# A change to a kernel

A Trainium2 kernel in raw Bass. Each change is traced through the code before it is run; then its result is given, and at the end why.

## The inputs

From the reference program:

~~~python
D_MODEL = 1024
BATCH = 1
SEQ = 512
DEPTH = 2
N_MIXERS = 2
SSM_GROUP = 16
SSM_GROUPS = D_MODEL // SSM_GROUP
SSM_STATE = 64
CONV_WIDTH = 3
FFN_HIDDEN = ((8 * D_MODEL + 3 * 256 - 1) // (3 * 256)) * 256
N_SSM_LAYERS = (DEPTH + 1) // 2
N_CONV_LAYERS = DEPTH // 2
RMS_EPS = 1e-6
DT_MIN = 1e-3
DT_MAX = 1e-1
N_ATTN_LAYERS = (DEPTH + 1) // 2
N_HGRN_LAYERS = DEPTH // 2
ATTN_HEAD_DIM = 64
ATTN_HEADS = D_MODEL // ATTN_HEAD_DIM
DILATED_PATTERNS = ((128, 1), (512, 4), (2048, 16))
N_GROUPS = len(DILATED_PATTERNS)
ROPE_THETA = 10000.0
HGRN_EXPAND = 128
HGRN_HEADS = D_MODEL // HGRN_EXPAND
HGRN_DK = HGRN_EXPAND
HGRN_DV = D_MODEL // HGRN_HEADS
HGRN_CHUNK = 64
D_FF = 4 * D_MODEL
LN_EPS = 1e-5
DEEPNORM_ALPHA = (2 * DEPTH) ** 0.25
DEEPNORM_BETA = (8 * DEPTH) ** -0.25
F32 = jnp.float32
_drawn_inputs = setup_inputs
def setup_inputs(seed=0):
    out = dict(first_inputs(seed))
    for name, value in second_inputs(seed + 1).items():
        if name != "x":
            out[name + "_2"] = value
    return out
def setup_inputs(seed=0):
    import zlib
    import numpy as np
    out = dict(_drawn_inputs(seed))
    spreads = {}
    factors = {'norm1_g': 4.498,
     'norm2_g': 6.319,
     'b_ada': 2.91,
     'ssm_a_re': 64.0,
     'ssm_a_im': 47.384,
     'ssm_log_step': 55.64,
     'ssm_b_re': 64.0,
     'ssm_b_im': 64.0,
     'ssm_c_re': 64.0,
     'ssm_c_im': 64.0,
     'final_g': 2.819,
     'hgrn_norm_g_2': 24.077,
     'lb_logits_2': 8.0}
    for name, (base, spread) in spreads.items():
        noise = np.random.default_rng([zlib.crc32(name.encode()), seed]).standard_normal(out[name].shape)
        drawn = base * np.exp(spread * noise) if base else spread * noise
        out[name] = __import__('jax').numpy.asarray(drawn.astype(out[name].dtype))
    for name, factor in factors.items():
        out[name] = (out[name] * factor).astype(out[name].dtype)
    return out
~~~

## The kernel

This version passes the check below. Parts that the changes do not touch are left out, as marked.

~~~python
import math
from contextlib import ExitStack
import numpy as np
from concourse import mybir
from concourse.alu_op_type import AluOpType as ALU
F32 = mybir.dt.float32
F32R = mybir.dt.float32r
BF16 = mybir.dt.bfloat16
I32 = mybir.dt.int32
ACT = mybir.ActivationFunctionType
AX = mybir.AxisListType
P = 128
D = 1024
T = 512
KT = D // P
# ... lines 16 to 25 left out
P_SSM = 0
P_FFN_A = P_SSM + 4
P_CONV = P_FFN_A + 17
P_CONVO = P_CONV + 8
P_FFN_B = P_CONVO + 2
P_ATTN = P_FFN_B + 17
P_ATTNO = P_ATTN + 24
P_FFN_C = P_ATTNO + 2
P_HGRN = P_FFN_C + 16
P_HGRNO = P_HGRN + 8
P_FFN_D = P_HGRNO + 2
N_PAIRS = P_FFN_D + 16
def half_width(p):
    if P_CONV <= p < P_CONVO:
        return (4 * 384, 4 * 384)
    if P_ATTN <= p < P_ATTNO:
        return {0: (2048, 2048), 1: (1024, 1024), 2: (1536, 1536)}[(p - P_ATTN) % 3]
    if P_HGRN <= p < P_HGRNO:
# ... lines 44 to 47 left out
def build(nc, xT, xU, cT, adaw, bada, norms, s5a, s5bc, s5d, wstream, convw, lnp, hgn, lbl,
          rot, masks, hmask, consts, jsel, gsel, out):
    with ExitStack() as ctx:
        masks = masks.bitcast(BF16)
        def sem(name):
            return ctx.enter_context(nc.semaphore(name))
        def sb(name, shape, dt=F32, c=ctx):
            return c.enter_context(nc.sbuf_tensor(name, shape, dt))
        X = sb("X", [P, KT, T])
        Gh = sb("Gh", [P, KT, T], F32R)
        Gl = sb("Gl", [P, KT, T], F32R)
        raw = sb("raw", [P, 2, HALF])
        cst = sb("cst", [P, 3 * P + 4])
        ident, ones_d, ones_h = cst[:, 0:P], cst[:, P:2 * P], cst[:, 2 * P:3 * P]
# ... lines 62 to 71 left out
        sq = sb("sq", [P, 2, T])
        Rn = sb("Rn", [P, T])
        PS = ctx.enter_context(nc.psum_tensor("PS", [P, 8, 512], F32))
# ... lines 75 to 100 left out
        Kf = sb("Kf", [P, 8, P], c=s5)
        u_s = sb("u_s", [P, 2, T], c=s5)
        U_s = sb("U_s", [P, 2, 8, NC_S5], c=s5)
        rt = sb("rt", [P, 4, 4 * NC_S5], c=s5)
        ZZ = sb("ZZ", [P, 2, 4 * NC_S5], c=s5)
        WW = sb("WW", [P, 2, 4 * NC_S5], c=s5)
        Xin = sb("Xin", [P, 2, 4, NC_S5 + 1], c=s5)
        Yi = sb("Yi", [64, 8, 8, 16], c=s5)
        yv = sb("yv", [P, T], c=s5)
        yg = sb("yg", [P, T], c=s5)
        s5.close()
        Hh = sb("Hh", [P, KT, T], F32R)
        Hl = sb("Hl", [P, KT, T], F32R)
        Wh = sb("Wh", [P, 2, 2 * HALF], F32R)
        Wl = sb("Wl", [P, 2, 2 * HALF], F32R)
# ... lines 116 to 121 stand in the diff
        MK1 = sb("MK1", [P, 256], BF16, c=at)
        QK = sb("QK", [P, 6, T], c=at)
        V = sb("V", [P, 4, 3 * P], c=at)
        swp = mu
        Pr = nv[:, :, :].rearrange("p a t -> p (a t)")[:, 0:768]
        PT = nv[:, :, :].rearrange("p a t -> p (a t)")[:, 768:1536]
        sm = sb("sm", [P, 2, 4], c=at)
        at.close()
        hg = ExitStack()
        HM = sb("HM", [P, 4, P], c=hg)
        RST = sb("RST", [P, T], c=hg)
        HQ, HKD, HKE, HS0, HS1 = (sb(n, [P, T], c=hg) for n in ("HQ", "HKD", "HKE", "HS0", "HS1"))
        Hq = (HQ, sq[:, 1, :])
        Hkd = (HKD, tmp[:, 1, :])
        Hke = (HKE, tmp[:, 2, :])
        Hf = (HS1, nv[:, 0, :])
        Hb = (HS0, tmp[:, 0, :])
        Heb = (tmp[:, 3, :], nv[:, 2, :])
        Hemb = (mu, nv[:, 1, :])
        HkT = (HS0, mu)
        Ham = (HS1, tmp[:, 0, :])
        Hv = (nv[:, 0, :], nv[:, 2, :])
        Hln = (nv[:, 1, :], HS0)
# ... lines 145 to 154 left out
        consts_in = sem("consts_in")
        x_in = sem("x_in")
        xu_in = sem("xu_in")
        late_in = sem("late_in")
        raw_in = [sem("raw_in0"), sem("raw_in1")]
        ada_used = sem("ada_used")
        ada2_in = [sem("ada2_in0"), sem("ada2_in1")]
        ada2_used, c2_in, c2_act = sem("ada2_used"), sem("c2_in"), sem("c2_act")
        split_h = sem("split_h")
        split_l = sem("split_l")
        acc_ready = sem("acc_ready")
        free_act = sem("free_act")
        free_dve = sem("free_dve")
        out_done = sem("out_done")
        v_ord = sem("v_ord")
# ... lines 170 to 175 stand in the diff
        nm_v = sem("nm_v")
        nm_r0 = sem("nm_r0")
        nm_t = sem("nm_t")
        nm_h = sem("nm_h")
        nm_l = sem("nm_l")
        class Order:
            def __init__(self, eng, s):
                self.eng, self.s, self.n = eng, s, 0
            def step(self, ins):
                ins.then_inc(self.s, 1)
                self.n += 1
            def sync(self):
                self.eng.wait_ge(self.s, self.n)
            def link(self, ins):
                self.step(ins)
                self.sync()
        s5_s = {n: sem("s5_" + n) for n in (
            "fir", "mods", "cact", "ab", "sel", "rn", "ru", "abu", "tab", "e", "f", "tr", "ftc", "kx", "kf", "inc",
            "xin", "inter", "yi", "y", "yv", "g", "gh", "gl", "u", "prm_a", "prm_v")}
        lb_diff, lb_done = sem("lb_diff"), sem("lb_done")
        hid_t = sem("hid_t")
        hid_f = sem("hid_f")
        hid_h = sem("hid_h")
        hid_l = sem("hid_l")
        at_s = {n: sem("at_" + n) for n in ("swap", "swf", "qk", "v", "s", "max", "p", "pn", "pt", "ptc", "o", "otl")}
        hg_s = {n: sem("hg_" + n) for n in (
# ... lines 202 to 204 left out
            "ln",
# ... lines 206 to 213 left out
            "kt",
# ... lines 215 to 219 left out
            "sq",
# ... lines 221 to 228 left out
        HID = {"A": 0, "CV": 22, "B": 30, "C": 52, "D": 84}
        @block.sync
        def _(sp):
# ... lines 232 to 235 left out
            sp.dma_start(X[:, :, :], xT).then_inc(x_in, 16)
# ... lines 237 to 261 left out
            load_run(P_CONV, P_CONVO)
            load_run(P_CONVO, P_FFN_B)
# ... lines 264 to 266 left out
            sp.wait_ge(nm_x, 8 * 4)
# ... lines 268 to 272 left out
                for q in range(3):
                    load(P_ATTN + 3 + 3 * i + q, half_width(P_ATTN + q))
            load_run(P_ATTNO, P_HGRN)
            load(P_HGRN, half_width(P_HGRN))
            load(P_HGRN + 1, half_width(P_HGRN + 1))
            sp.wait_ge(nm_x, 8 * 6)
            for dst, src in ((HM[:, :, :], hmask[:, 0:4 * P].rearrange("p (r k) -> p r k", r=4)), (RST[:, :], hmask[:, 4 * P:4 * P + T])):
                sp.dma_start(dst, src).then_inc(late_in, 16)
            with sp.Fori(0, 3) as i:
                for q in range(2):
                    load(P_HGRN + 2 + 2 * i + q, half_width(P_HGRN + q))
            load_run(P_HGRNO, N_PAIRS)
            sp.wait_ge(nm_l, 8 * 8)
            sp.dma_start(out, X[:, :, :]).then_inc(out_done, 16)
            sp.wait_ge(out_done, 16)
# ... lines 288 to 302 stand in the diff
            last.then_inc(s5_s["sel"], 1)
            pe.wait_ge(s5_s["rn"], 1)
            rr = Rn[0:1, :].rearrange("p (c j) -> p j c", j=CL)
            for j in range(CL):
                last = mm(PS[:, 2, 0:NC_S5], JS[:, j, :], rr[:, j, :], start=j == 0, stop=j == CL - 1)
            last.then_inc(s5_s["ru"], 1)
            pe.wait_ge(s5_s["abu"], 1)
            def s5_lags(t):
                b = t % 2
                pe.wait_ge(s5_s["f"], t + 1)
                if t:
                    pe.wait_ge(s5_s["ftc"], t)
                for c in range(2):
                    for i in range(4):
                        last = nc.tensor.transpose(PS[:, 1 + c, i * P:(i + 1) * P], Ft[:, b, c, i, :, :].rearrange("p j h -> p (j h)"), ident)
# ... lines 318 to 321 left out
                for e in range(2):
                    r = slice(64 * e, 64 * e + 64)
                    for c in range(2):
                        last = mm(PS[r, 3, :], Bb[r, b, c, :], Et[r, b, c, 0:8, :, :].rearrange("p l i h -> p (l i h)"),
                                  start=c == 0, stop=c == 1)
                last.then_inc(s5_s["kx"], 1)
            def s5_increments(t):
# ... lines 329 to 333 left out
                for i in range(4):
                    for e in range(2):
                        for c in range(2):
                            last = mm(PS[64 * e:64 * e + 64, 4, c * 256 + i * 64:c * 256 + i * 64 + 64],
# ... lines 338 to 341 left out
            for t in range(KT):
# ... lines 343 to 348 left out
                for l in range(CL):
                    last = mm(yp[:, :, l:CL], Kf[:, l, :], uv[:, :, 0:CL - l], start=l == 0, stop=False, skip_group_check=True)
# ... lines 351 to 356 left out
                for g in range(8):
                    e, i = g // 4, g % 4
                    r = slice(64 * e, 64 * e + 64)
                    for c in range(2):
                        last = mm(PS[0:64, 5 + g // 4, (g % 4) * P:(g % 4) * P + P], Xin[r, c, i, 0:NC_S5],
                                  Et[r, b, c, 1:9, i, :], start=c == 0, stop=c == 1)
                last.then_inc(s5_s["inter"], 1)
                if t + 1 < KT:
                    s5_increments(t + 1)
                pe.wait_ge(s5_s["yi"], t + 1)
                for j in range(CL):
                    last = mm(yp[:, :, j], Yi[:, j, :, :].rearrange("p g h -> p (g h)"), ident[0:64, 0:64], start=False, stop=j == CL - 1, skip_group_check=True)
                last.then_inc(s5_s["y"], 1)
            def wait_pair(p):
                pe.wait_ge(split_l, 2 * p + 2)
# ... lines 372 to 378 stand in the diff
                    if ready is not None and m == 0:
                        ready(k)
                    c0 = (k // 4) * HALF + (k % 4) * w + m * P
                    o = PS[:, 4 * s + m, :]
                    mm(o, Wh[:, s, c0:c0 + P], xl[:, k, :], start=k == 0, stop=False)
                    mm(o, Wl[:, s, c0:c0 + P], xh[:, k, :], start=False, stop=False)
                    last = mm(o, Wh[:, s, c0:c0 + P], xh[:, k, :], start=False, stop=k == kt - 1)
                    if k == kt - 1:
                        last.then_inc(acc_ready, 1 if m < nt - 1 else 5 - nt)
                if by_k:
                    for k in range(lead):
                        for m in range(nt):
                            one(k, m)
                    for m in range(nt):
                        for k in range(lead, kt):
                            one(k, m)
                else:
# ... lines 396 to 403 stand in the diff
                return lambda k: pe.wait_ge(hid_l, first + k + 1)
            def swiglu(p0, n, name):
                h0 = HID[name]
                p, done = p0, 0
                for ci, tiles in enumerate(DFF_CHUNKS0):
                    for j in range(tiles // 2):
                        first = ci == 0 and j == 0
                        product(p, p % 2, KT, 4, Hh, Hl, by_k=first, ready=after_norm(n) if first else None)
# ... lines 412 to 418 stand in the diff
                    done += tiles
            def sq_relu(p0, n, name, ln):
                h0 = HID[name]
                for ci in range(4):
                    for j in range(4):
                        p = p0 + 4 * ci + j
                        first = ci == 0 and j == 0
# ... lines 426 to 454 stand in the diff
            pe.wait_ge(late_in, 16 * 9)
            for un in range(8):
                p = P_ATTN + 3 * un
                product(p, p % 2, KT, 4, Hh, Hl, by_k=un == 0, ready=after_norm(4) if un == 0 else None)
                if un:
                    pe.wait_ge(at_s["otl"], 2 * un)
                product(p + 1, (p + 1) % 2, KT, 2, Hh, Hl)
                p2 = p + 2
                s = p2 % 2
                wait_pair(p2)
                for r in range(4):
                    for perm, n0, n1 in ((False, 0, P), (True, P, 3 * P)):
                        for k in range(KT):
                            c0 = (k // 4) * HALF + (k % 4) * 384
                            o = PS[:, 4 * s + r, n0:n1]
                            mm(o, tokens(Hl, k, r, perm), Wh[:, s, c0 + n0:c0 + n1], start=k == 0, stop=False)
                            mm(o, tokens(Hh, k, r, perm), Wl[:, s, c0 + n0:c0 + n1], start=False, stop=False)
                            last = mm(o, tokens(Hh, k, r, perm), Wh[:, s, c0 + n0:c0 + n1], start=False, stop=k == KT - 1)
                    last.then_inc(acc_ready, 1)
                sb0, tb0 = 4 * (1 - s), 4 * s
                pe.wait_ge(free_act, p2)
                pe.wait_ge(free_dve, p2)
                pe.wait_ge(at_s["qk"], 6 * (un + 1))
                def scores(g):
# ... lines 479 to 486 left out
                    mm(PS[:, b, :], identb[:, :], MK0[:, r, :], start=True, stop=False)
                    mm(PS[:, b, :], q[0], QK[rows, 1, :], start=False, stop=True)
                    mm(PS[:, b + 1, 0:256], identb[:, :], MK1[:, :], start=True, stop=False, skip_group_check=True)
                    mm(PS[:, b + 1, 0:P], q[1], k[1], start=False, stop=False, skip_group_check=True)
                    mm(PS[:, b + 1, P:2 * P], q[2], k[2], start=False, stop=True, skip_group_check=True).then_inc(at_s["s"], 1)
                scores(0)
                def outputs(g):
# ... lines 494 to 496 left out
                    for j in range(6):
                        v = V[:, j, 64 * h:64 * h + 64] if j < 4 else V[:, r, (j - 3) * P + 64 * h:(j - 3) * P + 64 * h + 64]
                        last = mm(PS[64 * h:64 * h + 64, tb0 + 2 + h, r * P:(r + 1) * P], v, PT[:, j * P:(j + 1) * P], start=j == 0, stop=j == 5)
                    last.then_inc(at_s["o"], 1)
                for g in range(8):
                    if g < 7:
                        scores(g + 1)
                    if g:
                        outputs(g - 1)
                    tot = 8 * un + g
                    pe.wait_ge(at_s["pn"], tot + 1)
                    if g == 0:
                        pe.wait_ge(at_s["v"], un + 1)
                    if g == 0 and un:
                        pe.wait_ge(at_s["ptc"], tot)
                    for j in range(6):
                        last = nc.tensor.transpose(PS[:, tb0 + j // 4, (j % 4) * P:(j % 4) * P + P], Pr[:, j * P:(j + 1) * P], ident)
# ... lines 514 to 520 stand in the diff
                p = P_HGRN + 2 * un
                product(p, 0, KT, 4, Hh, Hl, by_k=un == 0, ready=after_norm(6) if un == 0 else None, lead=6)
                wait_pair(p + 1)
                for r in range(4):
                    for k in range(KT):
                        c0 = (k // 4) * HALF + (k % 4) * 256
                        o = PS[:, 4 + r, 0:256]
                        tk = slice(r * P, (r + 1) * P)
                        mm(o, Hl[:, k, tk], Wh[:, 1, c0:c0 + 256], start=k == 0, stop=False)
                        mm(o, Hh[:, k, tk], Wl[:, 1, c0:c0 + 256], start=False, stop=False)
                        last = mm(o, Hh[:, k, tk], Wh[:, 1, c0:c0 + 256], start=False, stop=k == KT - 1)
                    last.then_inc(acc_ready, 1)
                for h in range(2):
                    g = 2 * un + h
                    if h == 0:
# ... lines 536 to 540 left out
                    last.then_inc(hg_s["kt"], 1)
                    for r in range(4):
                        last = mm(PS[:, 4 * h, r * P:(r + 1) * P], Hkd[h][:, r * P:(r + 1) * P], Hq[h][:, r * P:(r + 1) * P], start=True, stop=True)
                    last.then_inc(hg_s["a"], 1)
                for h in range(2):
# ... lines 546 to 549 left out
                    for c in range(7):
                        rows = slice(64 * (c % 2), 64 * (c % 2) + 64)
                        last = mm(PS[:, 4 * h + 2 + c % 2, (c // 2) * P:(c // 2) * P + P], kT[rows, c // 2, :], vh[rows, c // 2, :], start=True, stop=True)
                    last.then_inc(hg_s["kv"], 1)
                for h in range(2):
                    g = 2 * un + h
                    vh = HV[:, :, h * P:(h + 1) * P]
                    pe.wait_ge(hg_s["am"], g + 1)
                    pe.wait_ge(hg_s["st"], g + 1)
                    am = Ham[h][:, :].rearrange("p (r i) -> p r i", r=4)
                    for r in range(4):
                        mm(PS[:, 4 * h, r * P:(r + 1) * P], vh[:, r, :], am[:, r, :], start=True, stop=False, skip_group_check=True)
                        for c in (2 * r, 2 * r + 1):
                            if c:
                                last = mm(PS[:, 4 * h, c * 64:c * 64 + 64], SS[:, c - 1, :], Hq[h][:, c * 64:c * 64 + 64],
                                          start=False, stop=c % 2 == 1, skip_group_check=True)
                    last.then_inc(hg_s["o"], 1)
                    if h == 0:
                        pe.wait_ge(hg_s["sq"], g + 1)
                        mm(PS[:, 1, :], ones_h, sq[:, 0, :], start=True, stop=True).then_inc(hg_s["ms"], 1)
# ... lines 570 to 588 stand in the diff
                A(Rn[:, :], nv[:, 1, :], ACT.Exp, scale=-0.5).then_inc(nm_r0, 1)
            def split(p, widths):
                s = p % 2
                for h in range(2):
                    act.wait_ge(raw_in[h], 16 * (N_ADA // 2 + p + 1))
                    if h == 0 and p >= 2:
                        act.wait_ge(acc_ready, 4 * (p - 1))
                    nc.scalar.copy(Wh[:, s, h * HALF:h * HALF + widths[h]], raw[:, h, 0:widths[h]]).then_inc(split_h, 1)
            def ahead(p):
                if p + 1 < N_PAIRS:
                    split(p + 1, half_width(p + 1))
            def norm(n, shift=None):
                squares(n)
                if n == 2:
                    act.wait_ge(s5_s["mods"], 2)
                rsqrt_estimate(n)
                for k in range(KT):
                    act.wait_ge(nm_t, 8 * (n - 1) + k + 1)
                    if shift is None:
                        nc.scalar.copy(Hh[:, k, :], X[:, k, :]).then_inc(nm_h, 1)
                    else:
                        A(Hh[:, k, :], tmp[:, k % 4, :], ACT.Identity, bias=shift(k)).then_inc(nm_h, 1)
            act.wait_ge(consts_in, 160)
            A(c_act[:, :], c_act[:, :], ACT.Silu).then_inc(s5_s["cact"], 1)
            act.wait_ge(s5_s["prm_v"], 1)
            A(prm[:, 10, :], prm[:, 9, :], ACT.Sin).then_inc(s5_s["prm_a"], 1)
            A(prm[:, 11, :], prm[:, 9, :], ACT.Sin, scale=0.5).then_inc(s5_s["prm_a"], 1)
            act.wait_ge(x_in, 16)
            squares(0)
            act.wait_ge(nm_v, 1)
            o.link(A(yv[:, :], yg[:, :], ACT.Ln))
            A(u_s[:, 0, :], yv[:, :], ACT.Exp, scale=-0.5).then_inc(nm_r0, 1)
# ... lines 621 to 626 left out
            for t in range(KT):
                if t + 1 < KT:
                    s5_ft(t + 1)
                act.wait_ge(s5_s["inter"], t + 1)
                if t:
                    act.wait_ge(s5_s["y"], t)
                nc.scalar.copy(Yi[:, :, :, :].rearrange("p j g h -> p g j h"),
                               PS[0:64, 5:7, :].rearrange("p b (g j h) -> p (b g) j h", g=4, j=8)).then_inc(s5_s["yi"], 1)
                act.wait_ge(s5_s["yv"], t + 1)
                if t:
                    act.wait_ge(s5_s["gl"], t)
                o.link(A(yg[:, :], yv[:, :], ACT.Gelu_apprx_tanh))
                nc.scalar.copy(Gh[:, t, :], yg[:, :]).then_inc(s5_s["gh"], 1)
            act.wait_ge(s5_s["gl"], KT)
            act.wait_ge(s5_s["y"], KT)
            act.wait_ge(s5_s["mods"], 1)
            split(0, half_width(0))
            for j in range(4):
                p = P_SSM + j
                ahead(p)
                for m in range(2):
                    if j:
                        act.wait_ge(hid_f, 2 * (j - 1) + m + 1)
                    act.wait_ge(acc_ready, 4 * p + 3 + m)
                    A(tmp[:, m, :], PS[:, 4 * (p % 2) + 2 + m, :], ACT.Sigmoid).then_inc(hid_t, 1)
                act.wait_ge(hid_t, 2 * j + 2)
                act.sem_inc(free_act, 1)
            norm(1, lambda k: MODS[:, 24 + k:25 + k])
            hc = [8, 0]
            def act_free(n_hid_t):
                act.wait_ge(hid_t, n_hid_t)
                act.sem_inc(free_act, 1)
            def up_pair(p, func, g0, nt):
                ahead(p)
                for m in range(nt):
                    t = hc[1] + m
                    act.wait_ge(acc_ready, 4 * p + m + 1)
                    if t >= 4:
                        act.wait_ge(hid_l, t - 3)
                    A(tmp[:, t % 4, :], PS[:, 4 * (p % 2) + m, :], func).then_inc(hid_t, 1)
                hc[0] += nt
                act_free(hc[0])
                for m in range(nt):
                    t = hc[1] + m
                    act.wait_ge(hid_f, 8 + t + 1)
                    nc.scalar.copy(Gh[:, g0 + m, :], tmp[:, t % 4, :]).then_inc(hid_h, 1)
                hc[1] += nt
            def down_pair(p):
                ahead(p)
                act.sem_inc(free_act, 1)
            def swiglu(p0):
                p = p0
                for tiles in DFF_CHUNKS0:
                    for j in range(tiles // 2):
# ... lines 681 to 686 left out
            A(c_act2[:, :], c_act2[:, :], ACT.Silu).then_inc(c2_act, 1)
# ... lines 688 to 690 left out
            o.link(A(LB[:, 3, :], LB[:, 2, :], ACT.Sigmoid, scale=-1.0))
            A(LB[:, 2, :], LB[:, 2, :], ACT.Sigmoid).then_inc(lb_done, 1)
            for j in range(8):
# ... lines 694 to 698 left out
                A(tmp[:, 2, :], PS[:, 4 * (p % 2) + 1, :], ACT.Identity).then_inc(hid_t, 1)
# ... lines 700 to 702 left out
                nc.scalar.copy(Gh[:, j, :], tmp[:, 3, :]).then_inc(hid_h, 1)
                hc[1] += 1
            for j in range(2):
                down_pair(P_CONVO + j)
# ... lines 707 to 710 left out
            for un in range(8):
                p = P_ATTN + 3 * un
                for q in range(3):
                    ahead(p + q)
                    s = (p + q) % 2
                    if q == 2:
# ... lines 717 to 719 left out
                        act.sem_inc(free_act, 1)
# ... lines 721 to 730 left out
                    act.sem_inc(free_act, 1)
                for g in range(8):
# ... lines 733 to 737 left out
                    A(Pr[:, :], PS[:, b:b + 2, :].rearrange("p b n -> p (b n)")[:, 0:768], ACT.Exp, bias=sm[:, 0, g % 4:g % 4 + 1],
# ... lines 739 to 743 left out
            for j in range(2):
                down_pair(P_ATTNO + j)
# ... lines 746 to 756 left out
            for un in range(4):
# ... lines 758 to 761 left out
                for h in range(2):
                    act.wait_ge(acc_ready, 4 * p + 1 + h)
                    A(Hf[h][:, :], PS[:, h, :], ACT.Sigmoid).then_inc(hg_s["sf"], 1)
                    A(Hemb[h][:, :], PS[:, h, :], ACT.Sigmoid, scale=-1.0).then_inc(hg_s["sf"], 1)
                for h in range(2):
                    act.wait_ge(hg_s["f"], 2 * un + h + 1)
                    A(Hf[h][:, :], Hf[h][:, :], ACT.Ln).then_inc(hg_s["ln"], 1)
                for h in range(2):
                    g = 2 * un + h
                    act.wait_ge(hg_s["b"], g + 1)
                    A(Heb[h][:, :], Hb[h][:, :], ACT.Exp).then_inc(hg_s["ex"], 1)
                    act.wait_ge(hg_s["k1"], g + 1)
                    A(Hemb[h][:, :], Hb[h][:, :], ACT.Exp, scale=-1.0).then_inc(hg_s["ex"], 1)
                    act.wait_ge(hg_s["bd"], g + 1)
                    A(Hf[h][:, :], Hf[h][:, :], ACT.Exp).then_inc(hg_s["ex"], 1)
                act.wait_ge(hg_s["ex"], 6 * un + 6)
                for h in range(2):
                    act.wait_ge(acc_ready, 4 * p + 3 + h)
                    A(Hb[h][:, :], PS[:, 2 + h, :], ACT.Sigmoid).then_inc(hg_s["sg"], 1)
# ... lines 781 to 783 left out
                for h in range(2):
                    g = 2 * un + h
                    act.wait_ge(hg_s["ke"], g + 1)
                    act.wait_ge(hg_s["kt"], g + 1)
                    nc.scalar.copy(HkT[h][:, :], PS[:, 4 * h + 1, :]).then_inc(hg_s["ktc"], 1)
                for h in range(2):
                    g = 2 * un + h
                    act.wait_ge(hg_s["o"], g + 1)
                    A(sq[:, h, :], PS[:, 4 * h, :], ACT.Square).then_inc(hg_s["sq"], 1)
                    nc.scalar.copy(Hkd[h][:, :], PS[:, 4 * h, :]).then_inc(hg_s["oc"], 1)
                    act.wait_ge(hg_s["oc"], g + 1)
                    act.sem_inc(free_act, 1)
                for h in range(2):
                    act.wait_ge(hg_s["v2"], 2 * un + h + 1)
                    o.step(A(Hln[h][:, :], Hv[h][:, :], ACT.Ln))
                o.sync()
                for h in range(2):
                    A(Hr[h][:, :], Hln[h][:, :], ACT.Exp, scale=-0.5).then_inc(hg_s["r0"], 1)
                for h in range(2):
                    g = 2 * un + h
                    act.wait_ge(hg_s["on"], g + 1)
                    nc.scalar.copy(Gh[:, g, :], Hon[:, :]).then_inc(hg_s["gh"], 1)
            for j in range(2):
                down_pair(P_HGRNO + j)
            norm(7, lambda k: LNP[:, 5, k:k + 1])
            sq_relu(P_FFN_D)
            squares(8)
            rsqrt_estimate(8)
        @block.vector
        def _(dve):
            o = Order(dve, v_ord)
            V_ = nc.vector
            TT, TS, STT = V_.tensor_tensor, V_.tensor_scalar, V_.scalar_tensor_tensor
            link, step, sync = o.link, o.step, o.sync
            def low(p, widths):
                s = p % 2
                for h in range(2):
                    dve.wait_ge(split_h, 2 * p + h + 1)
                    w = slice(h * HALF, h * HALF + widths[h])
                    TT(Wl[:, s, w], raw[:, h, 0:widths[h]], Wh[:, s, w].bitcast(F32), ALU.subtract).then_inc(split_l, 1)
            def ahead(p):
                if p + 1 < N_PAIRS:
                    low(p + 1, half_width(p + 1))
            def newton(r, v, a, b):
# ... lines 828 to 945 left out
            dve.wait_ge(nm_mm, 8)
# ... lines 947 to 965 left out
            def s5_u(t):
# ... lines 967 to 969 left out
                link(STT(u_s[:, b, :], X[:, t, :], AB_f[:, 0, t:t + 1], Rn[:, :], ALU.mult, ALU.mult))
# ... lines 971 to 994 left out
            for t in range(KT):
# ... lines 996 to 1018 left out
                dve.sem_inc(s5_s["xin"], 1)
                if t + 1 < KT:
                    s5_u(t + 1)
                    s5_kf(t + 1)
                ada(8 + 2 * t)
                ada(9 + 2 * t)
                if t + 2 < KT:
                    s5_uu(t + 2)
                dve.wait_ge(s5_s["y"], t + 1)
                if t:
                    dve.wait_ge(s5_s["gh"], t)
                STT(yv[:, :], u_s[:, b, :], S5D[:, t:t + 1], PS[:, 7, :], ALU.mult, ALU.add).then_inc(s5_s["yv"], 1)
                dve.wait_ge(s5_s["gh"], t + 1)
                TT(Gl[:, t, :], yg[:, :], Gh[:, t, :].bitcast(F32), ALU.subtract).then_inc(s5_s["gl"], 1)
            dve.wait_ge(ada_used, N_ADA)
# ... lines 1034 to 1039 stand in the diff
                ahead(p)
                for m in range(2):
                    t = 2 * j + m
                    dve.wait_ge(hid_t, t + 1)
                    v = PS[:, 4 * (p % 2) + m, :]
# ... lines 1045 to 1050 stand in the diff
                bank = 4 * ((LAST[n] + 1) % 2)
                if ln is not None:
# ... lines 1053 to 1062 stand in the diff
                        step(TT(tmp[:, k % 4, :], X[:, k, :], mu[:, :], ALU.subtract))
                dve.wait_ge(nm_r0, n + 1)
                newton(Rn[:, :], nv[:, 2, :], nv[:, 0, :], nv[:, 1, :])
                def scaled(k):
                    if ln is not None:
                        if k >= AHEAD:
                            link(TT(tmp[:, k % 4, :], X[:, k, :], mu[:, :], ALU.subtract))
                        STT(tmp[:, k % 4, :], tmp[:, k % 4, :], gain(k), Rn[:, :], ALU.mult, ALU.mult).then_inc(nm_t, 1)
                    elif bias is None:
                        STT(X[:, k, :], X[:, k, :], gain(k), Rn[:, :], ALU.mult, ALU.mult).then_inc(nm_t, 1)
                    else:
                        STT(tmp[:, k % 4, :], X[:, k, :], gain(k), Rn[:, :], ALU.mult, ALU.mult).then_inc(nm_t, 1)
                def lowp(k):
                    hh = Hh[:, k, :].bitcast(F32)
                    if ln is not None:
                        dve.wait_ge(nm_t, 8 * (n - 1) + k + 1)
                        if last:
                            TS(X[:, k, :], tmp[:, k % 4, :], bias(k), None, ALU.add).then_inc(nm_l, 1)
                            return
                        link(TS(X[:, k, :], tmp[:, k % 4, :], bias(k), None, ALU.add))
                        dve.wait_ge(nm_h, 8 * (n - 1) + k + 1)
                        TT(Hl[:, k, :], X[:, k, :], hh, ALU.subtract).then_inc(nm_l, 1)
                    elif bias is None:
                        dve.wait_ge(nm_h, 8 * (n - 1) + k + 1)
                        TT(Hl[:, k, :], X[:, k, :], hh, ALU.subtract).then_inc(nm_l, 1)
# ... lines 1088 to 1096 left out
            def hidden_out(t, g):
                dve.wait_ge(hid_h, t + 1)
                TT(Gl[:, g, :], tmp[:, t % 4, :], Gh[:, g, :].bitcast(F32), ALU.subtract).then_inc(hid_l, 1)
# ... lines 1100 to 1106 left out
                    else:
                        step(ins)
            def up_swiglu(p, g0):
                ahead(p)
                for m in range(2):
                    t = hc[1] + m
                    dve.wait_ge(hid_t, hc[0] + m + 1)
                    dve.wait_ge(acc_ready, 4 * p + 3 + m)
                    TT(tmp[:, t % 4, :], PS[:, 4 * (p % 2) + 2 + m, :], tmp[:, t % 4, :], ALU.mult).then_inc(hid_f, 1)
                dve.wait_ge(hid_f, 8 + hc[1] + 2)
                dve.sem_inc(free_dve, 1)
                for m in range(2):
                    hidden_out(hc[1] + m, g0 + m)
                hc[0] += 2
                hc[1] += 2
            def down(p, m0, add, final=None, ln=False):
                ahead(p)
                for m in range(4):
                    dve.wait_ge(acc_ready, 4 * p + m + 1)
                    ins = add(m0 + m, PS[:, 4 * (p % 2) + m, :])
                    if final is None:
                        step(ins)
# ... lines 1129 to 1142 stand in the diff
                    dve.wait_ge(nm_x, 8 * (final - 1) + m0 + 4)
                dve.sem_inc(free_dve, 1)
            def swiglu(p0, g2, n):
                p = p0
                if p0 == P_FFN_A:
                    dve.wait_ge(c2_act, 1)
                for tiles in DFF_CHUNKS0:
                    for j in range(tiles // 2):
                        up_swiglu(p, 2 * j)
                        if P_FFN_A <= p < P_FFN_A + 12:
                            ada2(2 * (p - P_FFN_A))
                            ada2(2 * (p - P_FFN_A) + 1)
                        p += 1
                    for d in range(2):
                        down(p, 4 * d, lambda k, ps: STT(X[:, k, :], ps, MODS[:, g2 + k:g2 + k + 1], X[:, k, :], ALU.mult, ALU.add),
                             n if tiles == DFF_CHUNKS0[2] else None)
# ... lines 1159 to 1162 left out
            def deepnorm(first):
                if first:
                    return lambda k, ps: STT(X[:, k, :], X[:, k, :], ALPHA, ps, ALU.mult, ALU.add)
                return lambda k, ps: TT(X[:, k, :], X[:, k, :], ps, ALU.add)
            def sq_relu(p0, n):
                for ci in range(4):
                    for j in range(2):
# ... lines 1170 to 1175 left out
                        dve.sem_inc(free_dve, 1)
# ... lines 1177 to 1195 left out
            for j in range(8):
# ... lines 1197 to 1208 left out
                dve.sem_inc(free_dve, 1)
                dve.wait_ge(hid_h, t + 1)
                TT(Gl[:, j, :], tmp[:, 3, :], Gh[:, j, :].bitcast(F32), ALU.subtract).then_inc(hid_l, 1)
                hc[0] += 1
                hc[1] += 1
            for j in range(2):
                down(P_CONVO + j, 4 * j, lambda k, ps: STT(X[:, k, :], ps, MODS[:, 64 + k:65 + k], X[:, k, :], ALU.mult, ALU.add), 3)
# ... lines 1216 to 1220 left out
            for un in range(8):
                p = P_ATTN + 3 * un
                for q in range(3):
                    ahead(p + q)
                    s = (p + q) % 2
                    if q == 2:
                        dve.sem_inc(free_dve, 1)
# ... lines 1228 to 1237 left out
                    dve.sem_inc(free_dve, 1)
                def head_out(h):
# ... lines 1240 to 1242 left out
                    hi = Gh[rows, un, :].rearrange("p (n r) -> p r n", r=4)
                    link(V_.tensor_copy(hi, src))
                    TT(Gl[rows, un, :].rearrange("p (n r) -> p r n", r=4), src, hi.bitcast(F32), ALU.subtract).then_inc(at_s["otl"], 1)
                for g in range(8):
# ... lines 1247 to 1250 left out
                    link(V_.reduce_max(sm[:, 0, sl], PS[:, b:b + 2, :].rearrange("p b n -> p (b n)")[:, 0:768], AX.X))
# ... lines 1252 to 1258 left out
            for j in range(2):
                down(P_ATTNO + j, 4 * j, deepnorm(True), 5, True)
            norm(5, lambda k: LNP[:, 0, k:k + 1], lambda k: LNP[:, 1, k:k + 1], LN_EPS, ln=0)
            sq_relu(P_FFN_C, 6)
            norm(6, lambda k: LNP[:, 2, k:k + 1], lambda k: LNP[:, 3, k:k + 1], LN_EPS, ln=1)
            dve.wait_ge(late_in, 16 * 11)
            dve.wait_ge(lb_done, 1)
            for un in range(4):
# ... lines 1267 to 1275 left out
                for h in range(2):
                    g = 2 * un + h
                    dve.wait_ge(hg_s["ln"], g + 1)
# ... lines 1279 to 1313 left out
                for h in range(2):
# ... lines 1315 to 1319 left out
                    dve.sem_inc(free_dve, 1)
                for h in range(2):
# ... lines 1322 to 1327 left out
                    TT(Gl[:, g, :], Hon[:, :], Gh[:, g, :].bitcast(F32), ALU.subtract).then_inc(hg_s["gl"], 1)
            for j in range(2):
                down(P_HGRNO + j, 4 * j, deepnorm(True), 7, True)
            norm(7, lambda k: LNP[:, 4, k:k + 1], lambda k: LNP[:, 5, k:k + 1], LN_EPS, ln=2)
            sq_relu(P_FFN_D, 8)
            norm(8, lambda k: LNP[:, 6, k:k + 1], lambda k: LNP[:, 7, k:k + 1], LN_EPS, ln=3, last=True)
        @block.gpsimd
        def _(pool):
# ... lines 1336 to 1341 left out
            pord = sem("pool_ord")
# ... lines 1343 to 1380 left out
def layout(x, c, norm1_g, norm2_g, w_ada, b_ada, ssm_a_re, ssm_a_im, ssm_log_step, ssm_b_re, ssm_b_im, ssm_c_re, ssm_c_im,
# ... lines 1382 to 1419 left out
    def swiglu(wi, wd):
        h = 0
        for tiles in DFF_CHUNKS0:
            for j in range(tiles // 2):
                c0 = h + 256 * j
                add(np.concatenate([wi[:, c0:c0 + 256], wi[:, FFN0 + c0:FFN0 + c0 + 256]], 1))
            for d_ in range(2):
                add(wd[h:h + tiles * P, 512 * d_:512 * d_ + 512])
            h += tiles * P
# ... lines 1429 to 1510 left out
~~~

## The check

Each version is built for the chip and then run in the instruction-level simulator with its race detector on. The run must end, and the outputs must be finite and agree with the reference within bounds. A version can fail by a data race, a semaphore race, a deadlock, NaN or inf, wrong values, a read of memory that it has not written, or a refusal by the build. The simulator fills memory that was never written with NaN and refuses most reads of bytes that still belong to an earlier tile.

## Change 1, to the kernel above

~~~diff
--- before.py
+++ after.py
@@ -116,6 +116,7 @@
         tmp = sb("tmp", [P, 4, T])
         nv = sb("nv", [P, 3, T])
         mu = sb("mu", [P, T])
+        SQA = nv[:, 1, :]
         at = ExitStack()
         ROT = tmp[:, 2:4, :]
         MK0 = sb("MK0", [P, 4, 512], BF16, c=at)
@@ -170,6 +171,7 @@
         a_ord = sem("a_ord")
         nm_x = sem("nm_x")
         nm_sq = sem("nm_sq")
+        nm_sa = sem("nm_sa")
         nm_mm = sem("nm_mm")
         nm_xs = sem("nm_xs")
         nm_mean = sem("nm_mean")
@@ -288,15 +290,20 @@
         @block.tensor
         def _(pe):
             mm = nc.tensor.matmul
-            def norm_sums(n, bank, ln, ks=None):
-                for k in range(KT) if ks is None else ks:
-                    pe.wait_ge(nm_sq, 8 * n + k + 1)
-                    mm(PS[:, bank, :], ones_d, sq[:, k % 2, :], start=k == 0, stop=k == KT - 1).then_inc(nm_mm, 1)
+            def norm_sums(n, bank, ln):
+                pe.wait_ge(nm_sa, 6 * n)
+                mm(PS[:, bank, :], ones_d, SQA, start=True, stop=False)
                 if ln is not None:
                     pe.wait_ge(nm_xs, ln + 1)
-                    mm(PS[:, bank + 1, :], ones_d, nv[:, 0, :], start=True, stop=True).then_inc(nm_mean, 1)
+                    mm(PS[:, bank + 1, :], ones_d, nv[:, 0, :], start=True, stop=False)
+                    pe.wait_ge(nm_x, 8 * n)
+                    mm(PS[:, bank + 1, :], ones_d, X[:, KT - 1, :], start=False, stop=True).then_inc(nm_mean, 1)
+                pe.wait_ge(nm_sq, 8 * n + 8)
+                mm(PS[:, bank, :], ones_d, sq[:, 1, :], start=False, stop=True).then_inc(nm_mm, 1)
             pe.wait_ge(consts_in, 160)
-            norm_sums(0, 7, None)
+            for k in range(KT):
+                pe.wait_ge(nm_sq, k + 1)
+                mm(PS[:, 7, :], ones_d, sq[:, k % 2, :], start=k == 0, stop=k == KT - 1).then_inc(nm_mm, 1)
             pe.wait_ge(s5_s["ab"], 1)
             for g8 in range(8):
                 last = mm(PS[:, 1, 16 * g8:16 * g8 + 16], GS[:, g8, :], AB_f[:, :, :].rearrange("p a t -> p (a t)"), start=True, stop=True)
@@ -372,7 +379,7 @@
                 if not isinstance(p, int) or p >= 2:
                     pe.wait_ge(free_act, p - 1)
                     pe.wait_ge(free_dve, p - 1)
-            def product(p, s, kt, nt, xh, xl, by_k=False, ready=None, between=None, lead=4):
+            def product(p, s, kt, nt, xh, xl, by_k=False, ready=None, lead=4):
                 wait_pair(p)
                 w = nt * P
                 def one(k, m):
@@ -396,8 +403,6 @@
                     for m in range(nt):
                         for k in range(kt):
                             one(k, m)
-                        if between is not None:
-                            between(m)
             def after_norm(n):
                 return lambda k: pe.wait_ge(nm_l, 8 * (n - 1) + k + 1)
             def after_hidden(first):
@@ -412,7 +417,7 @@
                         p += 1
                     for d in range(2):
                         if d == 1 and ci == 2:
-                            last_product(p, n + 1, tiles, DOWN)
+                            last_product(p, n + 1, tiles)
                         else:
                             product(p, p % 2, tiles, 4, Gh, Gl, by_k=d == 0, ready=after_hidden(h0 + done) if d == 0 else None)
                         p += 1
@@ -426,29 +431,23 @@
                         if j < 2:
                             product(p, j % 2, KT, 4, Hh, Hl, by_k=first, ready=after_norm(n) if first else None, lead=6)
                         elif j == 3 and ci == 3:
-                            last_product(p, n + 1, KT, DOWN, ln)
+                            last_product(p, n + 1, KT, ln)
                         else:
                             product(p, j % 2, KT, 4, Gh, Gl, by_k=j == 2, ready=after_hidden(h0 + 8 * ci) if j == 2 else None)
-            def last_product(p, n, kt, done, ln=None):
-                bank = 4 * ((p + 1) % 2)
-                def sums(m):
-                    if m == 1:
-                        pe.wait_ge(free_act, p)
-                        pe.wait_ge(free_dve, p)
-                    if m in done:
-                        norm_sums(n, bank, None, done[m])
-                product(p, p % 2, kt, 4, Gh, Gl, between=sums)
-                norm_sums(n, bank, ln, range(max(max(r) for r in done.values()) + 1, KT))
-            DOWN = {1: range(0, 2), 2: range(2, 4), 3: range(4, 6)}
+            def last_product(p, n, kt, ln=None):
+                product(p, p % 2, kt, 4, Gh, Gl)
+                pe.wait_ge(free_act, p)
+                pe.wait_ge(free_dve, p)
+                norm_sums(n, 4 * ((p + 1) % 2), ln)
             for j in range(3):
                 product(P_SSM + j, j % 2, KT, 4, Gh, Gl, by_k=j == 0,
                         ready=(lambda k: pe.wait_ge(s5_s["gl"], k + 1)) if j == 0 else None)
-            last_product(P_SSM + 3, 1, KT, {3: range(0, 6)})
+            last_product(P_SSM + 3, 1, KT)
             swiglu(P_FFN_A, 1, "A")
             for j in range(8):
                 product(P_CONV + j, (P_CONV + j) % 2, KT, 3, Hh, Hl, by_k=j == 0, ready=after_norm(2) if j == 0 else None)
             product(P_CONVO, P_CONVO % 2, KT, 4, Gh, Gl, by_k=True, ready=after_hidden(HID["CV"]))
-            last_product(P_CONVO + 1, 3, KT, DOWN)
+            last_product(P_CONVO + 1, 3, KT)
             swiglu(P_FFN_B, 3, "B")
             def tokens(x, k, r, perm):
                 return x[:, k, r * P:(r + 1) * P] if not perm else x[:, k, :].rearrange("p (n r) -> p r n", r=4)[:, r, :]
@@ -514,7 +513,7 @@
                     last.then_inc(at_s["pt"], 1)
                 outputs(7)
             product(P_ATTNO, P_ATTNO % 2, KT, 4, Gh, Gl, by_k=True, ready=lambda k: pe.wait_ge(at_s["otl"], 2 * (k + 1)))
-            last_product(P_ATTNO + 1, 5, KT, DOWN, 0)
+            last_product(P_ATTNO + 1, 5, KT, 0)
             sq_relu(P_FFN_C, 5, "C", 1)
             pe.wait_ge(late_in, 16 * 11)
             for un in range(4):
@@ -570,19 +569,24 @@
                 pe.wait_ge(hg_s["sq"], 2 * un + 2)
                 mm(PS[:, 5, :], ones_h, sq[:, 1, :], start=True, stop=True).then_inc(hg_s["ms"], 1)
             product(P_HGRNO, P_HGRNO % 2, KT, 4, Gh, Gl, by_k=True, ready=lambda k: pe.wait_ge(hg_s["gl"], k + 1))
-            last_product(P_HGRNO + 1, 7, KT, DOWN, 2)
+            last_product(P_HGRNO + 1, 7, KT, 2)
             sq_relu(P_FFN_D, 7, "D", 3)
         @block.scalar
         def _(act):
             o = Order(act, a_ord)
             A = nc.scalar.activation
             def squares(n):
+                nc.scalar.preload_act_table_set("natural_log_exp_and_others")
                 for k in range(KT):
                     if n:
                         act.wait_ge(nm_x, 8 * (n - 1) + k + 1)
-                    if 8 * n + k >= 2:
-                        act.wait_ge(nm_mm, 8 * n + k - 1)
-                    A(sq[:, k % 2, :], X[:, k, :], ACT.Square).then_inc(nm_sq, 1)
+                    if n == 0 and k >= 2:
+                        act.wait_ge(nm_mm, k - 1)
+                    if n and k < 2:
+                        act.wait_ge(nm_mm, 7 + n)
+                    if n and k >= 3:
+                        act.wait_ge(nm_sa, 6 * (n - 1) + k - 2)
+                    A(SQA if n and k == 0 else sq[:, k % 2, :], X[:, k, :], ACT.Square).then_inc(nm_sq, 1)
             def rsqrt_estimate(n):
                 act.wait_ge(nm_v, n + 1)
                 o.link(A(nv[:, 1, :], nv[:, 2, :], ACT.Ln))
@@ -1034,6 +1038,12 @@
             link(TT(MODS[:, 16:48], MODS[:, 16:48], bada_s[:, 16:48], ALU.add))
             link(STT(AM[:, 1, :], MODS[:, 32:40], 1.0, NRM[:, 1, :], ALU.add, ALU.mult))
             dve.sem_inc(s5_s["mods"], 1)
+            def add_square(n, k):
+                if 1 <= k < KT - 1:
+                    dve.wait_ge(nm_sq, 8 * n + k + 1)
+                    if k > 1:
+                        dve.wait_ge(nm_sa, 6 * (n - 1) + k - 1)
+                    TT(SQA, SQA, sq[:, k % 2, :], ALU.add).then_inc(nm_sa, 1)
             low(0, half_width(0))
             for j in range(4):
                 p = P_SSM + j
@@ -1045,6 +1055,7 @@
                     STT(tmp[:, 2 + m, :], v, MODS[:, 16 + t:17 + t], tmp[:, m, :], ALU.mult, ALU.mult).then_inc(hid_f, 1)
                     dve.wait_ge(hid_f, t + 1)
                     TT(X[:, t, :], X[:, t, :], tmp[:, 2 + m, :], ALU.add).then_inc(nm_x, 1)
+                    add_square(1, t)
                 dve.sem_inc(free_dve, 1)
             def norm(n, gain, bias, eps, ln=None, last=False):
                 AHEAD = 3
@@ -1053,10 +1064,10 @@
                     dve.wait_ge(nm_mean, ln + 1)
                     link(V_.tensor_copy(mu[:, :], PS[:, bank + 1, :]))
                     link(STT(nv[:, 0, :], mu[:, :], -1.0, mu[:, :], ALU.mult, ALU.mult))
-                    dve.wait_ge(nm_mm, 8 * n + 8)
+                    dve.wait_ge(nm_mm, 8 + n)
                     STT(nv[:, 2, :], PS[:, bank, :], eps, nv[:, 0, :], ALU.add, ALU.add).then_inc(nm_v, 1)
                 else:
-                    dve.wait_ge(nm_mm, 8 * n + 8)
+                    dve.wait_ge(nm_mm, 8 + n)
                     TS(nv[:, 2, :], PS[:, bank, :], eps, None, ALU.add).then_inc(nm_v, 1)
                 if ln is not None:
                     for k in range(AHEAD):
@@ -1129,14 +1140,15 @@
                         continue
                     ins.then_inc(nm_x, 1)
                     k = m0 + m
-                    if ln and k:
+                    if ln and 1 <= k < KT - 1:
                         dve.wait_ge(nm_x, 8 * (final - 1) + k + 1)
                         sync()
                         ins = TT(nv[:, 0, :], X[:, 0, :] if k == 1 else nv[:, 0, :], X[:, k, :], ALU.add)
-                        if k < KT - 1:
+                        if k < KT - 2:
                             step(ins)
                         else:
                             ins.then_inc(nm_xs, 1)
+                    add_square(final, k)
                 if final is None:
                     sync()
                 else:
~~~

### Trace

**Step 1. The diff, hunk by hunk.**
- `SQA = nv[:, 1, :]`: a new name for 512 fp32 columns of `nv`. No new space.
- `nm_sa`: a new semaphore.
- `norm_sums`: for n >= 1 it waits on `nm_sa` 6n and `nm_sq` 8n+8, and multiplies `SQA` and `sq[:, 1, :]` into `bank`. With `ln`, it multiplies `nv[:, 0, :]` and `X[:, 7, :]` into `bank + 1`. Norm 0 keeps its eight matmuls in PSUM bank 7.
- `product` loses `between`, and `last_product` loses `done`. The two `free_*` waits now come after the product.
- `squares`: a table-set preload, new waits on `nm_mm` and `nm_sa`, and k = 0 writes `SQA` when n >= 1.
- DVE `add_square(n, k)`: `SQA += sq[:, k % 2, :]` for k = 1..6, with waits on `nm_sq` and `nm_sa`.
- A call `add_square(1, t)` in the SSM output loop on DVE.
- `norm` waits on `nm_mm` 8 + n.
- `down`: the `nv[:, 0, :]` sum stops at k = 6, and `add_square(final, k)` is called after each tile.

**Step 2. Counts of the new semaphores.** Norm 0 gives `nm_mm` 8 increments and each later norm gives one. After norm n the value is 8 + n, which matches `dve.wait_ge(nm_mm, 8 + n)`. Before norm n it is 7 + n, which matches `act.wait_ge(nm_mm, 7 + n)`. `nm_sa` gains six per norm (k = 1..6), so 6n after norm n, which is the value PE waits for. `nm_sq` gains eight per norm from `squares`. The totals agree.

**Step 3. Reuse of `sq` within one norm.** At k = 3 ACT overwrites `sq[:, 1, :]`, which held k = 1. Its wait is `nm_sa` 6(n-1)+1, the add for k = 1. At k = 7 the wait is 6(n-1)+5, the add for k = 5. At k = 2 no `nm_sa` wait is made, but slot 0 was last read by the k = 6 add of the preceding norm, and PE waited for that add before the `nm_mm` value ACT sees at k = 0. Closed by the `nm_mm` wait.

**Step 4. Does the DVE wait in `add_square` let ACT reach the matching square? The FFN case.** Take a last down group with pairs p and p+1. DVE in `down(p)` runs `ahead(p)`, then tile 0 raises `nm_x`, tile 1 raises it again, and `add_square(n, 1)` waits for `nm_sq` 8n+2. ACT has `down_pair(p)` and `down_pair(p + 1)` before `squares(n)`. The second one splits p+2, which needs `acc_ready` 4(p+1), meaning all of PE's pair p. PE's pair p waits only for splits already made and for `free_act`/`free_dve` of p-1, so it finishes while DVE is blocked. The raw load of p+2 needs `low(p + 1)`, which `ahead(p)` issued before the block. The loading lines around `P_ATTN` are partly left out, so that boundary is not settled here. Nothing printed blocks this case.

**Step 5. The same question for the SSM output, n = 1.** DVE's loop for j in 0..3, m in 0..1, t = 2j + m is:
- `dve.wait_ge(hid_t, t + 1)`, then the `STT` with `then_inc(hid_f, 1)`;
- `TT(X...)` with `then_inc(nm_x, 1)`;
- `add_square(1, t)`.

ACT's order is all of `for j in range(4):`, and only after it `norm(1, ...)`, whose first act is `squares(1)`. Inside ACT's loop, for j > 0, stands `act.wait_ge(hid_f, 2 * (j - 1) + m + 1)`.

**Step 6. By hand.** Before the loop `nm_sq` = 8, from `squares(0)`.
- ACT j = 0: sigmoids into `tmp[:, 0]` and `tmp[:, 1]`; `hid_t` = 2, then `free_act` is raised.
- DVE t = 0: `hid_f` = 1, `nm_x` = 1. `add_square(1, 0)` does nothing, since k = 0.
- DVE t = 1: `hid_f` = 2, `nm_x` = 2. `add_square(1, 1)` executes `dve.wait_ge(nm_sq, 8 * 1 + 1 + 1)`, that is 10. The value is 8. DVE stops, before `dve.sem_inc(free_dve, 1)` for j = 0.
- ACT j = 1: it needs `hid_f` 1 and 2, which are present. With `acc_ready` from PE's pair 1, which needs no free wait since p < 2, `hid_t` can reach 4.
- ACT j = 2, m = 0: it needs `hid_f` >= 3. That increment belongs to DVE t = 2, which stands behind the blocked wait.

PE is held too: pair 2 waits for `free_dve` 1, which DVE never issued. Pair 2's `low` also never runs, as it is in DVE's `ahead(1)` at j = 1.

**Step 7. Can anything else raise `nm_sq` to 10?** The printed increments are those of `A(SQA if n and k == 0 else sq[...])...then_inc(nm_sq, 1)` in `squares`. `squares(0)` ran once, and `squares(1)` is reached only through `norm(1, ...)` after the ACT loop. DVE, the waiter, cannot jump ahead, because the Trainium skill gives VectorE and ScalarE strict FIFO queues. So DVE t = 1 waits for ACT's `squares(1)`, ACT's j = 2 waits for DVE's t = 2, and the ring is closed. In the earlier version DVE had no `nm_sq` wait; ACT could therefore finish the loop first.

**Step 8. Remaining places.** `SQA` shares bytes with `Pr`/`PT`, `Hemb[1]` and `Hln[0]`. `squares(5)` k = 0 follows `nm_x` 33, which follows `acc_ready` of `P_ATTNO`, which follows PE's last read of `PT`. For `ln`, `nv[:, 0]` now holds X0..X6 and PE adds X7 under `nm_x` 8n, so the mean is complete. Operands are legal: DVE's added `TT` has both inputs in SBUF, and the new matmul operands are SBUF fp32 of 512 columns. Whether the builder accepts the table-set name cannot be read here.

**Step 9. Weighing.** The ring of step 6 depends on no timing: every schedule arrives at DVE t = 1 needing `nm_sq` 10 with ACT unable to pass j = 2. It comes at the first norm after norm 0, before any later use of `SQA`. The forecast is a deadlock in the SSM output loop.

Verdict before the run: it deadlocks (chance of passing: 2 in 100).

### Result

The version deadlocked.

~~~text
DeadlockException: Deadlock detected!
simulate(): machine quiescent with 6 timeline(s) still parked — deadlock:
  Core 0: SP waits for DVE, DVE waits for ACT, ACT waits for SP.
  The program has branches, so an instruction said to be still to come may never run.
  Core 0: SP is stuck at I-21812 (FusedRegOps, just before kernel.py:253): split_l (Sem113) is 4 and must be >= 5. DVE I-17976 (TensorTensor, kernel.py:827) would add 1, but comes 2 instructions after I-17973, where DVE is stuck; 227 more instructions would add to it.
  Core 0: DVE is stuck at I-17973 (TensorTensor, kernel.py:1046): nm_sq (Sem121) is 8 and must be >= 10. ACT I-14633 (Activation, kernel.py:589) would add 1, but comes 18 instructions after I-14605, where ACT is stuck; 63 more instructions would add to it.
  Core 0: ACT is stuck at I-14605 (EventSemaphore, just before kernel.py:600): raw_in0 (Sem104) is 240 and must be >= 256. SP I-135 (DMACopy, kernel.py:253) adds 16 on each pass of its loop, and SP is stuck in that loop at I-21812; 20 more instructions would add to it.
  Core 0: PL is stuck at I-21752 (DMACopy, kernel.py:1392): ada2_used (Sem109) is 0 and must be >= 1. DVE I-18081 (TensorScalarPtr, kernel.py:1115) would add 1, but comes 64 instructions after I-17973, where DVE is stuck; 23 more instructions would add to it.
  Core 0: PE is stuck at I-1262 (EventSemaphore, just before kernel.py:390): split_l (Sem113) is 4 and must be >= 6. DVE I-17976 (TensorTensor, kernel.py:827) would add 1, but comes 2 instructions after I-17973, where DVE is stuck; 227 more instructions would add to it.
~~~

## Trying a fix

Steps 5 to 7 found it: DVE is stuck at `add_square(1, t)` with `nm_sq` 8 against 10. ACT, at `raw_in0` 240 of 256, precedes `squares(1)`; SP and PE lack `split_l`. The adds must follow DVE's whole output loop; the `down` calls already follow ACT's needed work.

~~~diff
--- before.py
+++ after.py
@@ -1056,6 +1056,7 @@
                     dve.wait_ge(hid_f, t + 1)
                     TT(X[:, t, :], X[:, t, :], tmp[:, 2 + m, :], ALU.add).then_inc(nm_x, 1)
-                    add_square(1, t)
                 dve.sem_inc(free_dve, 1)
+            for k in range(1, KT - 1):
+                add_square(1, k)
             def norm(n, gain, bias, eps, ln=None, last=False):
                 AHEAD = 3
~~~

DVE now finishes every `ahead(p)`, `hid_f`, `nm_x` and `free_dve` of the SSM output before it first waits for `nm_sq`, so ACT can reach `squares(1)`. The six adds and their waits keep their counts, and PE still waits for `nm_sa` 6. The remaining risk is a fault hidden until now: the `down` path in left-out lines, the reuse of `nv[:, 1, :]`, or the changed rounding of the sums. Chance of passing: 85 in 100.

The patched version passed the check.

The run confirms that the deadlock is gone and that the later norms pass too (not run on a chip). The patch cures the fault and keeps the change; it gives up only overlap of the adds with DVE's last output tiles. The cause's "the `down` calls already follow ACT's needed work" is false: DVE can wait in `down(p)` while ACT still has `down_pair(p + 1)` ahead. That is safe because `low(p + 1)` was already issued. The cause's "must follow DVE's whole output loop" is too strict: by the printed code ACT needs nothing of DVE's last pass (j = 3) to reach `squares(1)`, so the adds could begin after t = 5. The patch is a sufficient placement, not the only one.

## Why change 1 failed

A wait may stand only where its producer reaches the increment without needing anything that the waiter issues later in its own order. Before the change ACT squared after its loop as well, but DVE had no `nm_sq` wait there. The rule rests on the code and on the Trainium skill's page on debugging hangs, which lists unsatisfiable semaphore waits as a cause. A chip would be expected to hang too (not run).

The trace in hindsight. The forecast was right. Steps 5 and 6, and step 7's count of what can raise `nm_sq`, decided it.

Step 7's "ACT's j = 2 waits for DVE's t = 2" is false as the reported link. ACT parks earlier, in `split(3)`, on the raw load; that ring runs from ACT to SP to DVE's `low(2)`. The `hid_f` >= 3 wait of step 6 is real but never reached. Nor does PE reach step 6's wait for `free_dve` 1: `wait_pair(2)` parks first on `split_l` 6.

Step 3's "last read by the k = 6 add of the preceding norm" is false for n = 1: norm 0 has no adds, and PE's matmul read slot 0. It also fails for n = 7, where `ones_h, sq[:, 0, :]` reads later. For n = 1, `nm_mm` 8 still closes it. For n = 7, the read stands on PE before the `P_HGRNO` product, whose `acc_ready` comes before the `nm_x` that ACT awaits.

The build took the table-set name, settling step 8's doubt. Step 4's list of what PE's pair p waits for is too narrow: the first down pair also waits for `hid_l` through `after_hidden`. DVE issues those increments before `down(p)`, so the step's conclusion stands. Step 4 left the `P_ATTN` loads open; the patched version ran past them.

To carry over. When a reduction step moves onto an engine that also feeds the producer, check that the producing engine can reach the awaited work without anything that the waiter issues only after its wait, weight-load chain included.
